# A change to a kernel

A Trainium2 kernel in Tile for eight cores. Each change is traced through the code before it is run; then its result is given, and at the end why.

## The inputs

From the reference program:

~~~python
D_MODEL = 1024
BATCH = 1
SEQ = 1024
DEPTH = 1
D_MIX = D_MODEL
A_HEADS = 8
A_HEAD_DIM = 64
D_A = A_HEADS * A_HEAD_DIM
B_GROUPS = 8
B_GROUP_DIM = 64
D_B = B_GROUPS * B_GROUP_DIM
D_IN = 2 * D_A + D_B
CHUNK = 128
N_EXPERTS = 64
TOP_K = 8
N_EXPERT_GROUPS = 8
TOPK_GROUPS = 4
D_EXPERT = 256
D_SHARED = 256
ROUTED_SCALE = 2.5
EXPERT_BLOCK = 128
EPS = 1e-6
kernel_name = "hybrid_sgu_fnet_moe_encoder"
_drawn_inputs = setup_float32
def setup_float32(seed: int = 0) -> dict:
    key = jax.random.key(0)
    ks = jax.random.split(key, 22)
    f32 = jnp.float32
    L = DEPTH
    def nrm(k, shape, scale):
        return jax.random.normal(k, shape, f32) * scale
    return {
        "x": jax.random.normal(ks[0], (BATCH, SEQ, D_MODEL), f32),
        "norm1_g": 1.0 + nrm(ks[1], (L, D_MODEL), 0.01),
        "w_in": nrm(ks[2], (L, D_MODEL, D_IN), D_MODEL ** -0.5),
        "sgu_ln_g": 1.0 + nrm(ks[3], (L, D_A), 0.01),
        "sgu_ln_b": nrm(ks[4], (L, D_A), 0.02),
        "w_spatial": nrm(ks[5], (L, A_HEADS, CHUNK, CHUNK), CHUNK ** -0.5),
        "b_spatial": 1.0 + nrm(ks[6], (L, A_HEADS, CHUNK), 0.01),
        "out_norm_a_g": 1.0 + nrm(ks[7], (L, D_A), 0.01),
        "out_norm_b_g": 1.0 + nrm(ks[8], (L, D_B), 0.01),
        "w_out": nrm(ks[9], (L, D_MIX, D_MODEL), D_MIX ** -0.5),
        "norm2_g": 1.0 + nrm(ks[10], (L, D_MODEL), 0.01),
        "w_router": nrm(ks[11], (L, D_MODEL, N_EXPERTS), D_MODEL ** -0.5),
        "router_bias": nrm(ks[12], (L, N_EXPERTS), 0.01),
        "w_gate": nrm(ks[13], (L, N_EXPERTS, D_MODEL, D_EXPERT), D_MODEL ** -0.5),
        "w_up": nrm(ks[14], (L, N_EXPERTS, D_MODEL, D_EXPERT), D_MODEL ** -0.5),
        "w_down": nrm(ks[15], (L, N_EXPERTS, D_EXPERT, D_MODEL), D_EXPERT ** -0.5),
        "ws_gate": nrm(ks[16], (L, D_MODEL, D_SHARED), D_MODEL ** -0.5),
        "ws_up": nrm(ks[17], (L, D_MODEL, D_SHARED), D_MODEL ** -0.5),
        "ws_down": nrm(ks[18], (L, D_SHARED, D_MODEL), D_SHARED ** -0.5),
        "final_norm_g": 1.0 + nrm(ks[19], (D_MODEL,), 0.01),
    }
def setup_float32(seed=0):
    import zlib
    import numpy as np
    out = dict(_drawn_inputs(seed))
    spreads = {}
    factors = {}
    for name, (base, spread) in spreads.items():
        noise = np.random.default_rng([zlib.crc32(name.encode()), seed]).standard_normal(out[name].shape)
        drawn = base * np.exp(spread * noise) if base else spread * noise
        out[name] = __import__('jax').numpy.asarray(drawn.astype(out[name].dtype))
    for name, factor in factors.items():
        out[name] = (out[name] * factor).astype(out[name].dtype)
    return out
def setup_inputs():
    return {k: jnp.asarray(v).astype(jnp.bfloat16) for k, v in setup_float32(0).items()}
~~~

## The kernel

This version passes the check below.

~~~python
import ml_dtypes
import numpy as np
from concourse import bass, mybir
from concourse.libnrt import PhysicalAddress, get_dma_mask_from_physical, logical_to_physical_core_id
BF = mybir.dt.bfloat16
F16 = mybir.dt.float16
F32 = mybir.dt.float32
I32 = mybir.dt.int32
U32 = mybir.dt.uint32
OP = mybir.AluOpType
AF = mybir.ActivationFunctionType
AX = mybir.AxisListType
ALL = ("core_a", "core_b", "hbm")
G8 = [list(range(8))]
EPS = 1e-6
NB = 2
HC = 128
CAP = NB * HC
CC = HC // 16
def input_shard_spec():
    return {
        "x": (None, ALL, None),
        "w_gate": (None, ALL, None, None),
        "w_up": (None, ALL, None, None),
        "w_down": (None, ALL, None, None),
    }
def _tables():
    bf = ml_dtypes.bfloat16
    k = np.arange(1024)
    ang = 2 * np.pi * ((k[:, None] * k[None, :]) % 1024) / 1024.0
    C, S = np.cos(ang) / 16.0, np.sin(ang) / 16.0
    dft = np.zeros((8, 128, 8, 256), np.float32)
    for c in range(8):
        for t in range(8):
            dft[c, :, t, 0:128] = C[t * 128:(t + 1) * 128, c * 128:(c + 1) * 128]
            dft[c, :, t, 128:256] = S[t * 128:(t + 1) * 128, c * 128:(c + 1) * 128]
    d = np.arange(64)
    a64 = 2 * np.pi * ((d[:, None] * d[None, :]) % 64) / 64.0
    cd = np.kron(np.eye(2), np.cos(a64)) / 16.0
    sd = -np.kron(np.eye(2), np.sin(a64)) / 16.0
    i = np.arange(128)
    ident = np.eye(128)
    upper = (i[:, None] < i[None, :]).astype(np.float32)
    ones = np.ones((128, 128))
    rep = (i[:, None] % 16 == i[None, :] % 16).astype(np.float32)
    cst = np.concatenate([ident, cd, sd, upper, ones, rep], axis=1).astype(np.float16)
    sel = np.zeros((8, 512), np.float32)
    for h in range(8):
        sel[h, h * 64:(h + 1) * 64] = 1
    fc = np.zeros((128, 128), np.float32)
    fc[:, 0:16] = np.arange(16)[None, :]
    tri = (np.arange(8)[None, :] < np.arange(8)[:, None]).astype(np.float32)
    fc[:, 16:80] = tri.reshape(1, 64)
    fc[:, 80:88] = i[:, None] + 128 * np.arange(8)[None, :] + 1
    fc[:, 88:96] = (i[:, None] // 16 == np.arange(8)[None, :])
    fc[:, 96] = 1025 + i
    fc[:, 97] = 1153 + i
    fc[:, 98:114] = np.arange(16)[None, :] - 256
    return dft.astype(np.float16), cst, sel.astype(bf), fc
def kernel(tc, ins, outs):
    nc = tc.nc
    dft_np, cst_np, sel_np, fc_np = _tables()
    dft_d = nc.inline_tensor(dft_np, name="dft_tab")
    cst_d = nc.inline_tensor(cst_np, name="cst_tab")
    sel_d = nc.inline_tensor(sel_np, name="sel_tab")
    fc_d = nc.inline_tensor(fc_np, name="fc_tab")
    part = nc.dram_tensor("part", [1280, 1024], BF)
    dall = nc.dram_tensor("dall", [8, 128, 1024], F16)
    pid = nc.sync.partition_id()
    V, S, T, P, SY = nc.vector, nc.scalar, nc.tensor, nc.gpsimd, nc.sync
    with tc.sbuf_pool(name="sb", bufs=1) as sb, tc.sbuf_pool(name="rot", bufs=2) as rot, \
            tc.psum_pool(name="p1", bufs=4) as p1, tc.psum_pool(name="p2", bufs=2) as p2:
        def b1(shape, dtype=F32, name="b1"):
            return p1.tile(shape, dtype, tag="b1", name=name)
        def b2(shape, dtype=F32, name="b2"):
            return p2.tile(shape, dtype, tag="b2", name=name)
        def st(shape, dtype, name):
            return sb.tile(shape, dtype, name=name)
        ph1 = tc.sbuf_pool(name="ph1", bufs=1)
        ph1p = ph1.__enter__()
        def st1(shape, dtype, name):
            return ph1p.tile(shape, dtype, name=name)
        def expert_tiles(e, pool):
            res = []
            for lst, nm, src, shp in ((wg, "wg", "w_gate", [128, 8, 256]), (wu, "wu", "w_up", [128, 8, 256]),
                                      (wd, "wd", "w_down", [128, 2, 1024])):
                t = pool.tile(shp, BF, name="%s%d" % (nm, e))
                lst.append(t)
                res.append((t, src, e))
            return res
        def load_part(p, after=None):
            big(p[0][:], ins[p[1]][0, p[2]].rearrange("(k p) n -> p k n", p=128), after)
        def load_expert(e, pool, after=None):
            for p in expert_tiles(e, pool):
                load_part(p, after)
        e2w, scat, last_y = [], [], [None]
        paced, depth = [], [3]
        def big(out, in_, after=None):
            d = SY.dma_start(out=out, in_=in_)
            if after is not None:
                tc.add_manual_dep(d.ins, after.ins.name,
                                  mybir.DependencyInfo(mybir.DependencyClass.Sync, mybir.DependencyReason.DATA),
                                  reason="let the exchange go first")
            if len(paced) >= depth[0]:
                tc.add_manual_dep(d.ins, paced[-depth[0]].ins.name,
                                  mybir.DependencyInfo(mybir.DependencyClass.Sync, mybir.DependencyReason.DATA),
                                  reason="pace the loads")
            paced.append(d)
        x = st([128, 1024], BF, "x")
        SY.dma_start(out=x[:], in_=ins["x"][0])
        cst = st([128, 768], F16, "cst")
        S.dma_start(out=cst[:], in_=cst_d[:, :])
        vec = st1([24, 128], BF, "vec")
        S.dma_start(out=vec[0:8, :], in_=ins["norm1_g"][0].rearrange("(k p) -> k p", p=128))
        warm = st([128, 1], F32, "warm")
        V.memset(warm[:], 0.25)
        S.activation(warm[:], warm[:], AF.Gelu)
        zero = st([128, 1024], BF, "zero")
        V.memset(zero[:], 0.0)
        wtile = zero[:, 0:512]
        def warm_pe(n):
            pwm = b1([128, 512])
            for i in range(n):
                T.matmul(pwm[:], lhsT=wtile[:, 0:128], rhs=wtile, start=(i == 0), stop=(i == n - 1))
        warm_pe(14)
        win = st1([128, 8, 1536], BF, "win")
        win_v = ins["w_in"][0].rearrange("(k p) n -> p k n", p=128)
        def load_win(c0):
            for k0 in (0, 4):
                big(win[:, k0:k0 + 4, c0:c0 + 512], win_v[:, k0:k0 + 4, c0:c0 + 512])
        load_win(1024)
        SY.dma_start(out=vec[8:16, :], in_=ins["norm2_g"][0].rearrange("(k p) -> k p", p=128))
        SY.dma_start(out=vec[16:20, :], in_=ins["out_norm_a_g"][0].rearrange("(k p) -> k p", p=128))
        SY.dma_start(out=vec[20:24, :], in_=ins["out_norm_b_g"][0].rearrange("(k p) -> k p", p=128))
        load_win(512)
        rows = st1([1, 3072], BF, "rows")
        SY.dma_start(out=rows[:, 2048:2560], in_=ins["sgu_ln_g"][0:1, :])
        SY.dma_start(out=rows[:, 2560:3072], in_=ins["sgu_ln_b"][0:1, :])
        wsp = st1([128, 8, 128], BF, "wsp")
        SY.dma_start(out=wsp[:], in_=ins["w_spatial"][0].rearrange("h (a b) q -> (h a) b q", b=8))
        sel = st1([8, 512], BF, "sel")
        SY.dma_start(out=sel[:], in_=sel_d[:, :])
        bsp = st1([8, 128], BF, "bsp")
        SY.dma_start(out=bsp[:], in_=ins["b_spatial"][0])
        dft = st1([128, 8, 256], F16, "dft")
        big(dft[:], dft_d[bass.ds(pid, 1)].rearrange("o p t f -> (o p) t f"))
        big(win[:, 0:4, 0:512], win_v[:, 0:4, 0:512])
        wout = st1([128, 8, 1024], BF, "wout")
        wr = st([128, 8, 64], BF, "wr")
        rb = st([128, 64], BF, "rb")
        fc = st([128, 128], F32, "fc")
        wsgu = st([128, 8, 512], BF, "wsgu")
        wsd = st([128, 2, 1024], BF, "wsd")
        wg, wu, wd = [], [], []
        def load_shared(after):
            big(wsgu[:, :, 0:256], ins["ws_gate"][0].rearrange("(k p) n -> p k n", p=128), after)
            big(wsgu[:, :, 256:512], ins["ws_up"][0].rearrange("(k p) n -> p k n", p=128), after)
            big(wsd[:], ins["ws_down"][0].rearrange("(k p) n -> p k n", p=128), after)
        def load_rest(after):
            big(win[:, 4:8, 0:512], win_v[:, 4:8, 0:512], after)
            SY.dma_start(out=rows[:, 0:1024], in_=ins["norm2_g"][0:1, :])
            SY.dma_start(out=rows[:, 1024:2048], in_=ins["final_norm_g"][:].unsqueeze(0))
            wout_v = ins["w_out"][0].rearrange("(k p) n -> p k n", p=128)
            for k0 in (0, 2, 4, 6):
                big(wout[:, k0:k0 + 2, :], wout_v[:, k0:k0 + 2, :])
            SY.dma_start(out=wr[:], in_=ins["w_router"][0].rearrange("(k p) n -> p k n", p=128))
            SY.dma_start(out=rb[:], in_=ins["router_bias"][0].partition_broadcast(128))
            SY.dma_start(out=fc[:], in_=fc_d[:, :])
            for e in range(2):
                load_expert(e, sb)
            e2w.extend(expert_tiles(2, sb))
            load_part(e2w[0])
        gub = [[st([128, CAP], F32, "gu%d%d" % (i, j)) for j in range(2)] for i in range(2)]
        for i in range(2):
            for j in range(2):
                P.memset(gub[i][j][:], 0.0)
        ident = cst[:, 0:128]
        cdm, sdm = cst[:, 128:256], cst[:, 256:384]
        upper, ones, repm = cst[:, 384:512], cst[:, 512:640], cst[:, 640:768]
        identf = st([128, 128], F32, "identf")
        P.tensor_copy(identf[:], ident)
        wrf = st([128, 8, 64], F32, "wrf")
        identb = st([128, 128], BF, "identb")
        V.tensor_copy(identb[:], ident)
        pv = b1([128, 8], BF)
        T.transpose(pv[:], vec[0:8, :], identb[0:8, 0:8])
        gcol = st([128, 24], F32, "gcol")
        g1t = st([128, 8], F32, "g1t")
        V.tensor_copy(g1t[:], pv[:])
        g1c, g2c, gac, gbc = g1t[:], gcol[:, 8:16], gcol[:, 16:20], gcol[:, 20:24]
        mhalf_t = st([128, 1], F32, "mhalf")
        P.memset(mhalf_t[:], -0.5)
        mhalf = mhalf_t[:]
        def rstd_of(ss, n, name):
            r = st([128, 1], F32, name)
            V.tensor_scalar(r[:], ss, 1.0 / n, EPS, OP.mult, OP.add)
            P.tensor_tensor(r[:], r[:], mhalf, OP.pow)
            return r
        junk = st([128, 1024], BF, "junk")
        ss1 = st([128, 1], F32, "ss1")
        S.activation(junk[:], x[:], AF.Square, accum_out=ss1[:])
        r1 = rstd_of(ss1[:], 1024, "r1")
        xs = st1([128, 1024], F16, "xs")
        S.activation(xs[:, 0:512], x[:, 0:512], AF.Copy, scale=r1[:])
        V.tensor_scalar(xs[:, 512:1024], x[:, 512:1024], r1[:], None, OP.mult)
        px = b1([128, 8, 128], F16)
        for k in range(8):
            T.transpose(px[:, k, :], xs[:, k * 128:(k + 1) * 128], ident)
        xT = st1([128, 8, 128], F16, "xT")
        for k0 in (0, 4):
            V.tensor_tensor(xT[:, k0:k0 + 4, :], px[:, k0:k0 + 4, :],
                            g1c[:, k0:k0 + 4].unsqueeze(2).to_broadcast([128, 4, 128]), OP.mult)
        def proj(c0):
            ps = b1([128, 512])
            for k in range(8):
                T.matmul(ps[:], lhsT=xT[:, k, :], rhs=win[:, k, c0:c0 + 512], start=(k == 0), stop=(k == 7))
            return ps
        pz = proj(1024)
        zb = st1([128, 512], F16, "zb")
        S.copy(zb[:, 0:256], pz[:, 0:256])
        zcopy = V.tensor_copy(zb[:, 256:512], pz[:, 256:512])
        load_rest(zcopy)
        zall = st1([128, 8, 512], F16, "zall")
        with tc.collective(replica_groups=G8, shared_outs=[zall[:]], sems=1) as cc:
            (rs,) = cc.sems
            n = cc.remote_dma_broadcast_einops(zall[:], zb[:], remote_sem=rs, repeat="R p f -> S p R f")
            cc.wait_inc(rs, n, acquire=[zall[:]])
        g2r = st([128, 1024], BF, "g2r")
        fg = st([128, 1024], BF, "fg")
        lng = st1([128, 512], BF, "lng")
        lnb = st1([128, 512], BF, "lnb")
        oner = st1([1, 128], BF, "oner")
        V.memset(oner[:], 1.0)
        def row_bcast(i):
            dst = (lng[:], lnb[:], g2r[:, 0:512], g2r[:, 512:1024], fg[:, 0:512], fg[:, 512:1024])[i]
            c0 = (2048, 2560, 0, 512, 1024, 1536)[i]
            pr0 = b1([128, 512])
            T.matmul(pr0[:], lhsT=oner[:], rhs=rows[:, c0:c0 + 512], start=True, stop=True)
            S.copy(dst, pr0[:])
        row_bcast(0)
        row_bcast(1)
        pvv = proj(512)
        v = st1([128, 512], F32, "v")
        S.activation(v[:], pvv[:], AF.Gelu)
        wst = st1([128, 8, 128], BF, "wst")
        pw = b1([128, 8, 128], BF)
        for h_ in range(8):
            T.transpose(pw[:, h_, :], wsp[:, h_, :], identb[:])
        V.tensor_copy(wst[:].rearrange("q h (a b) -> q b h a", b=8), pw[:].rearrange("q b (h a) -> q b h a", h=8))
        pv2 = b1([128, 24], BF)
        T.transpose(pv2[:], vec[:], identb[0:24, 0:24])
        V.tensor_copy(gcol[:], pv2[:])
        bst = st([128, 6], F32, "bst")
        V.bn_stats(bst[:], v[:])
        mv = st([128, 2], F32, "mv")
        V.bn_aggr(mv[:], bst[:])
        rv = st([128, 1], F32, "rv")
        V.tensor_scalar(rv[:], mv[:, 1:2], EPS, None, OP.add)
        P.tensor_tensor(rv[:], rv[:], mhalf, OP.pow)
        vn = st1([128, 512], F32, "vn")
        V.scalar_tensor_tensor(vn[:], v[:], mv[:, 0:1], lng[:], OP.subtract, OP.mult)
        vl = st1([128, 512], F16, "vl")
        V.scalar_tensor_tensor(vl[:], vn[:], rv[:], lnb[:], OP.mult, OP.add)
        ab = st1([128, 4, 256], F16, "ab")
        for j2 in range(2):
            pab = b1([128, 2, 256])
            for jj in range(2):
                j = j2 * 2 + jj
                for t in range(8):
                    T.matmul(pab[:, jj, :], lhsT=zall[:, t, j * 128:(j + 1) * 128], rhs=dft[:, t, :],
                             start=(t == 0), stop=(t == 7))
            if j2 == 0:
                V.tensor_copy(ab[:, 0:2, :], pab[:])
            else:
                S.copy(ab[:, 2:4, :], pab[:])
        pu = proj(0)
        u = st1([128, 512], F16, "u")
        S.activation(u[:], pu[:], AF.Gelu)
        pm = b1([128, 512])
        T.matmul(pm[:], lhsT=bsp[:], rhs=sel[:], start=True, stop=False)
        for h_ in range(8):
            T.matmul(pm[:, h_ * 64:(h_ + 1) * 64], lhsT=wst[:, h_, :], rhs=vl[:, h_ * 64:(h_ + 1) * 64],
                     start=False, stop=(h_ == 7))
        ya = st1([128, 512], F16, "ya")
        V.tensor_tensor(ya[:], pm[:], u[:], OP.mult)
        pya = b1([128, 4, 128], F16)
        for j in range(4):
            T.transpose(pya[:, j, :], ya[:, j * 128:(j + 1) * 128], ident)
        yaT = st1([128, 4, 128], F16, "yaT")
        V.tensor_tensor(yaT[:], pya[:], gac.unsqueeze(2).to_broadcast([128, 4, 128]), OP.mult)
        pyb = b1([128, 4, 128])
        T.matmul(pyb[:], lhsT=cdm, rhs=ab[:, :, 0:128], start=True, stop=False)
        T.matmul(pyb[:], lhsT=sdm, rhs=ab[:, :, 128:256], start=False, stop=True)
        ybT = st1([128, 4, 128], F16, "ybT")
        V.tensor_tensor(ybT[:], pyb[:], gbc.unsqueeze(2).to_broadcast([128, 4, 128]), OP.mult)
        sqb = st1([128, 4, 128], BF, "sqb")
        S.activation(sqb[:], pyb[:], AF.Square)
        ssa = st([128, 1], F32, "ssa")
        S.activation(junk[:, 0:512], ya[:], AF.Square, accum_out=ssa[:])
        ra = rstd_of(ssa[:], 512, "ra")
        h = st([128, 1024], F32, "h")
        po = b2([128, 1024])
        for hf in range(2):
            for j in range(4):
                T.matmul(po[:, hf * 512:(hf + 1) * 512], lhsT=yaT[:, j, :],
                         rhs=wout[:, j, hf * 512:(hf + 1) * 512], start=(j == 0), stop=(j == 3))
            sl = slice(hf * 512, (hf + 1) * 512)
            V.scalar_tensor_tensor(h[:, sl], po[:, sl], ra[:], x[:, sl], OP.mult, OP.add)
        pss = b1([128, 1])
        for j in range(4):
            T.matmul(pss[:], lhsT=sqb[:, j, :], rhs=ones[:, 0:1], start=(j == 0), stop=(j == 3))
        rbn = rstd_of(pss[:], 512, "rbn")
        po2 = b2([128, 1024])
        for hf in range(2):
            for j in range(4):
                T.matmul(po2[:, hf * 512:(hf + 1) * 512], lhsT=ybT[:, j, :],
                         rhs=wout[:, 4 + j, hf * 512:(hf + 1) * 512], start=(j == 0), stop=(j == 3))
        ss2 = st([128, 2], F32, "ss2")
        for hf in range(2):
            sl = slice(hf * 512, (hf + 1) * 512)
            V.scalar_tensor_tensor(h[:, sl], po2[:, sl], rbn[:], h[:, sl], OP.mult, OP.add)
            S.activation(junk[:, sl], h[:, sl], AF.Square, accum_out=ss2[:, hf:hf + 1])
        S.activation(warm[:], ss2[:, 1:2], AF.Sigmoid)
        for i in range(2, 6):
            row_bcast(i)
        P.tensor_copy(wrf[:], wr[:])
        ss2t = st([128, 1], F32, "ss2t")
        V.tensor_tensor(ss2t[:], ss2[:, 0:1], ss2[:, 1:2], OP.add)
        r2 = rstd_of(ss2t[:], 1024, "r2")
        ph1.__exit__(None, None, None)
        ph3 = tc.sbuf_pool(name="ph3", bufs=1)
        fall = ph3.__enter__().tile([128, 8, 1024], BF, name="fall")
        xrp_cm = tc.sbuf_pool(name="xrp", bufs=8)
        xrp = xrp_cm.__enter__()
        ph2 = tc.sbuf_pool(name="ph2", bufs=1)
        ph2p = ph2.__enter__()
        hn16 = st([128, 1024], F16, "hn16")
        for hf in range(2):
            sl = slice(hf * 512, (hf + 1) * 512)
            V.scalar_tensor_tensor(hn16[:, sl], h[:, sl], r2[:], g2r[:, sl], OP.mult, OP.mult)
        gall = st([128, 8, 8], F32, "gall")
        cc_cm = tc.collective(replica_groups=G8, shared_outs=[dall[:], gall[:]], sems=2)
        cc = cc_cm.__enter__()
        s0, s1 = cc.sems
        n0 = cc.remote_dma_broadcast_einops(dall[:].rearrange("r p f -> p r f"), hn16[:],
                                            remote_sem=s0, repeat="R p f -> S p R f")
        hnf = st([128, 8, 128], F32, "hnf")
        hnT = st([128, 8, 128], BF, "hnT")
        for hf in range(2):
            ph = b1([128, 4, 128])
            for j in range(4):
                k = hf * 4 + j
                T.transpose(ph[:, j, :], h[:, k * 128:(k + 1) * 128], identf[:])
            V.tensor_tensor(hnf[:, hf * 4:hf * 4 + 4, :], ph[:],
                            g2c[:, hf * 4:hf * 4 + 4].unsqueeze(2).to_broadcast([128, 4, 128]), OP.mult)
        plg = b1([128, 64])
        for k in range(8):
            T.matmul(plg[:], lhsT=hnf[:, k, :], rhs=wrf[:, k, :], start=(k == 0), stop=(k == 7))
        sc = st([128, 8, 8], F32, "sc")
        S.activation(sc[:].rearrange("p g e -> p (g e)"), plg[:], AF.Sigmoid, scale=r2[:])
        S.activation(warm[:], sc[:, 0, 0:1], AF.Silu)
        bi = st([128, 8, 8], F32, "bi")
        V.tensor_tensor(bi[:].rearrange("p g e -> p (g e)"), sc[:].rearrange("p g e -> p (g e)"), rb[:], OP.add)
        m8 = st([128, 8, 8], F32, "m8")
        for g in range(8):
            V.max(m8[:, g, :], bi[:, g, :])
        gs = st([128, 8], F32, "gs")
        V.tensor_tensor(gs[:], m8[:, :, 0], m8[:, :, 1], OP.add)
        t4 = st([128, 8], F32, "t4")
        V.max(t4[:], gs[:])
        V.memset(t4[:, 4:8], 3e38)
        rg = st([128, 8], F32, "rg")
        V.match_replace(rg[:], t4[:], gs[:], -3e38)
        V.tensor_scalar(rg[:], rg[:], -2e38, -1e30, OP.is_ge, OP.mult)
        mk = st([128, 8, 8], F32, "mk")
        V.tensor_tensor(mk[:], bi[:], rg[:].unsqueeze(2).to_broadcast([128, 8, 8]), OP.add)
        t8 = st([128, 8], F32, "t8")
        V.max(t8[:], mk[:])
        rep = st([128, 8, 8], F32, "rep")
        V.match_replace(rep[:], t8[:], mk[:], -3e38)
        wt = st([128, 64], F32, "wt")
        wsum = st([128, 1], F32, "wsum")
        V.scalar_tensor_tensor(wt[:], rep[:].rearrange("p g e -> p (g e)"), -2e38,
                               sc[:].rearrange("p g e -> p (g e)"), OP.is_lt, OP.mult, accum_out=wsum[:])
        V.reciprocal(wsum[:], wsum[:])
        gates = st([128, 64], F32, "gates")
        gates_i = V.tensor_scalar(gates[:], wt[:], wsum[:], 2.5, OP.mult, OP.mult)
        n1 = cc.remote_dma_broadcast_einops(gall[:], gates[:], remote_sem=s1,
                                            rearrange="R p (S e) -> S p R e")
        cc.wait_inc(s0, n0, acquire=[dall[:]])
        cc.wait_inc(s1, n1, acquire=[gall[:]])
        cc_cm.__exit__(None, None, None)
        part_v = part[:, :].rearrange("(t p) f -> p t f", p=128)
        depth[0] = 2
        load_part(e2w[1], gates_i)
        load_part(e2w[2], gates_i)
        for t0 in (0, 2, 4, 6, 8):
            big(part_v[:, t0:t0 + 2, :], zero[:].unsqueeze(1).to_broadcast([128, 2, 1024]), gates_i)
        load_expert(3, ph2p)
        msk = st([128, 8, 8], BF, "msk")
        V.tensor_scalar(msk[:], gall[:], 0.0, None, OP.is_gt)
        ppos = b1([128, 8, 8])
        T.matmul(ppos[:], lhsT=upper, rhs=msk[:], start=True, stop=False)
        for t in (0, 1, 2, 4, 5, 6):
            end = 4 if t < 4 else 8
            T.matmul(ppos[:, t + 1:end, :], lhsT=ones,
                     rhs=msk[:, t, :].unsqueeze(1).to_broadcast([128, end - t - 1, 8]),
                     start=False, stop=(t == 6))
        pcnt = b1([1, NB, 8])
        for t in range(8):
            T.matmul(pcnt[:, t // 4, :], lhsT=ones[:, 0:1], rhs=msk[:, t, :], start=(t % 4 == 0), stop=(t % 4 == 3))
        cnt = st([1, 8], I32, "cnt")
        cntf = st([1, 8], I32, "cntf")
        V.tensor_reduce(cntf[:], pcnt[:].rearrange("p b e -> p e b"), AX.X, OP.max)
        most = st([1, 1], I32, "most")
        V.tensor_reduce(most[:], pcnt[:].rearrange("p b e -> p (b e)"), AX.X, OP.max)
        V.tensor_scalar(cnt[:], cntf[:], 1, HC, OP.max, OP.min)
        posi = st([128, 8, 8], I32, "posi")
        V.scalar_tensor_tensor(posi[:], msk[:], -4096.0, ppos[:], OP.mult, OP.add)
        pr = st([128, 8, 8], I32, "pr")
        pq = st([128, 8, 8], I32, "pq")
        V.tensor_scalar(pq[:], posi[:], 4, None, OP.arith_shift_right)
        V.tensor_scalar(pr[:], posi[:], 15, None, OP.bitwise_and)
        oa = st([128, 8, 8, 16], F16, "oa")
        oq = st([128, 8, 8, CC], F16, "oq")
        ob = st([128, 8, 8, 2, CC], F16, "ob")
        io = fc[:, 0:16]
        io2 = fc[:, 98:98 + CC]
        dm = fc[:, 88:96]
        xm = st([128, NB, 8, 2 * CC], F16, "xm")
        gsl = st([128, NB, 8], F32, "gsl")
        vsl = st([128, NB, 8], F32, "vsl")
        sidx = st([128, NB, 8], U32, "sidx")
        tmp = st([128, NB * 8, 2, CC], F32, "tmp")
        gidx = st([128, NB, 8], U32, "gidx")
        emp = st([128, NB, 8], F32, "emp")
        def dispatch(rnd):
            pqr = pq
            if rnd:
                V.tensor_scalar(pqx[:], pq[:], CC * rnd, None, OP.subtract)
                pqr = pqx
            for t0 in (0, 4):
                ts = slice(t0, t0 + 4)
                bc = [128, 4, 8, 16]
                bq = [128, 4, 8, CC]
                V.tensor_tensor(oq[:, ts, :, :], pqr[:, ts, :].unsqueeze(3).to_broadcast(bq),
                                io2.unsqueeze(1).unsqueeze(1).to_broadcast(bq), OP.is_equal)
                P.tensor_tensor(ob[:, ts, :, 1, :], oq[:, ts, :, :],
                                gall[:, ts, :].unsqueeze(3).to_broadcast(bq), OP.mult)
                V.tensor_tensor(oa[:, ts, :, :], pr[:, ts, :].unsqueeze(3).to_broadcast(bc),
                                io.unsqueeze(1).unsqueeze(1).to_broadcast(bc), OP.is_equal)
                for t in range(t0, t0 + 4):
                    S.activation(ob[:, t, :, 0, :], oq[:, t, :, :], AF.Copy, scale=fc[:, 80 + t:81 + t])
            px0 = b1([128, NB, 8, 2 * CC])
            for t in range(8):
                T.matmul(px0[:, t // 4], lhsT=oa[:, t, :, :].rearrange("p e r -> p (e r)"),
                         rhs=ob[:, t, :, :, :].rearrange("p e a c -> p (e a c)"), start=(t % 4 == 0),
                         stop=(t % 4 == 3))
            V.tensor_tensor(xm[:], px0[:], dm.unsqueeze(1).unsqueeze(3).to_broadcast([128, NB, 8, 2 * CC]), OP.mult)
            pidx = b1([128, NB * 8, 2, CC])
            T.matmul(pidx[:], lhsT=repm, rhs=xm[:], start=True, stop=True)
            V.tensor_tensor(tmp[:], pidx[:],
                            dm.unsqueeze(1).unsqueeze(1).to_broadcast([128, NB * 8, 2, CC]), OP.mult)
            V.tensor_reduce(vsl[:].rearrange("p b e -> p (b e)"), tmp[:, :, 0, :], AX.X, OP.add)
            V.tensor_scalar(gidx[:], vsl[:], -1.0, 0.0, OP.add, OP.max)
            V.tensor_reduce(gsl[:].rearrange("p b e -> p (b e)"), tmp[:, :, 1, :], AX.X, OP.add)
            for b in range(NB):
                V.tensor_scalar(emp[:, b, :], vsl[:, b, :], 0.0, fc[:, 96 + b:97 + b], OP.is_equal, OP.mult)
            V.scalar_tensor_tensor(sidx[:], vsl[:], -1.0, emp[:], OP.add, OP.add)
        pqx = st([128, 8, 8], I32, "pqx")
        dispatch(0)
        drows = dall[:].rearrange("r p f -> (r p) f")
        xrs, xgs, hTs, halves, last_g = {}, {}, {}, ([], []), []
        def gather(e, behind=None):
            for b in range(NB):
                xr = xrp.tile([128, 1024], F16, name="xr")
                g_i = P.indirect_dma_start(
                    out=xr[:], out_offset=None, in_=drows,
                    in_offset=bass.IndirectOffsetOnAxis(ap=gidx[:, b, e:e + 1], axis=0))
                if behind is not None:
                    tc.add_manual_dep(g_i.ins, behind.ins.name,
                                      mybir.DependencyInfo(mybir.DependencyClass.NoSync, mybir.DependencyReason.DATA),
                                      reason="the scatter goes first")
                last_g.append(g_i)
                xrs[e, b] = xr
        def turn(e):
            xg = rot.tile([128, 8, CAP], BF, name="xg")
            for b in range(NB):
                xr = xrs.pop((e, b))
                pt = b1([128, 8, 128], F16)
                for k in range(8):
                    T.transpose(pt[:, k, :], xr[:, k * 128:(k + 1) * 128], ident)
                (V.tensor_copy if b == 0 else S.copy)(xg[:, :, b * 128:(b + 1) * 128], pt[:])
            xgs[e] = xg
        def gate_up(e, dyn=True):
            xg = xgs.pop(e)
            hT = rot.tile([128, 2, CAP], BF, name="hT")
            def ts_(ap):
                return ap.shape_from_register(T.shape_register(e)) if dyn else ap
            def ss_(ap):
                return ap.shape_from_register(S.shape_register(e)) if dyn else ap
            for f in range(2):
                pgu = b1([128, 2, CAP])
                for i, w in enumerate((wg, wu)):
                    for k in range(8):
                        T.matmul(ts_(pgu[:, i, :]),
                                 lhsT=w[e][:, k, f * 128:(f + 1) * 128],
                                 rhs=ts_(xg[:, k, :]),
                                 start=(k == 0), stop=(k == 7))
                sgt, upt = gub[f]
                S.activation(ss_(sgt[:]), ss_(pgu[:, 0, :]), AF.Silu)
                S.activation(ss_(upt[:]), ss_(pgu[:, 1, :]), AF.Copy)
                V.tensor_tensor(hT[:, f, :], sgt[:], upt[:], OP.mult)
            hTs[e] = hT
        def down(e):
            hT = hTs.pop(e)
            for b in range(NB):
                pd = b2([128, 1024])
                for hf in range(2):
                    for f in range(2):
                        T.matmul(pd[:, hf * 512:(hf + 1) * 512], lhsT=hT[:, f, b * 128:(b + 1) * 128],
                                 rhs=wd[e][:, f, hf * 512:(hf + 1) * 512], start=(f == 0), stop=(f == 1))
                y = rot.tile([128, 1024], BF, name="y", bufs=4)
                S.activation(y[:, 0:512], pd[:, 0:512], AF.Copy, scale=gsl[:, b, e:e + 1])
                last_y[0] = V.tensor_scalar(y[:, 512:1024], pd[:, 512:1024], gsl[:, b, e:e + 1], None, OP.mult)
                sca = P.indirect_dma_start(out=part[:, :],
                                           out_offset=bass.IndirectOffsetOnAxis(ap=sidx[:, b, e:e + 1], axis=0),
                                           in_=y[:], in_offset=None, compute_op=OP.add)
                scat.append(sca)
                for other in halves[1 - b]:
                    tc.declare_no_dep(sca.ins, other, reason="the halves hold distinct tokens")
                halves[b].append(sca.ins)
        E = mybir.EngineType
        most_v = nc.values_load(most[0:1, 0:1], engines=[E.PE, E.Activation, E.DVE, E.Pool], min_val=0, max_val=512)
        _, counts = nc.values_load_multi_w_load_instructions(
            cnt[0:1, :], engines=[mybir.EngineType.PE, mybir.EngineType.Activation], min_val=1, max_val=HC,
            skip_runtime_bounds_check_because="clamped to 1..HC when written")
        for e in range(8):
            for eng in (T, S):
                eng.move_shape([eng.shape_register(e)], [((1, counts[e]), (HC, NB))])
        for e in range(4):
            gather(e)
        for e in range(4, 8):
            load_expert(e, ph2p, after=last_g[1])
        warm_pe(18)
        turn(0)
        for e in range(8):
            gate_up(e)
            if e + 1 < 8:
                turn(e + 1)
            down(e)
            if e < 4:
                gather(e + 4, scat[-1])
            if e == 4:
                load_shared(scat[-1])
            if e == 0:
                for i in range(8):
                    P.memset(fall[:, i, :], 0.0)
        with tc.If(most_v > HC):
            _, full = nc.values_load_multi_w_load_instructions(
                cntf[0:1, :], engines=[E.PE, E.Activation, E.DVE, E.Pool], min_val=0, max_val=512)
            for rnd in range(1, 512 // HC):
                with tc.If(most_v > HC * rnd):
                    dispatch(rnd)
                    for e in range(8):
                        with tc.If(full[e] > HC * rnd):
                            gather(e)
                            turn(e)
                            gate_up(e, dyn=False)
                            down(e)
        ph2.__exit__(None, None, None)
        tail = tc.sbuf_pool(name="tail", bufs=1)
        tailp = tail.__enter__()
        cuts = (slice(0, 512), slice(512, 768), slice(768, 1024))
        rcv = [tailp.tile([128, 8, c.stop - c.start], BF, name="rcv%d" % i) for i, c in enumerate(cuts)]
        part_s = part[0:1024, :].rearrange("(s p) f -> p s f", p=128)
        with tc.collective(replica_groups=G8, shared_outs=[t[:] for t in rcv], sems=3) as cc:
            for i, c in enumerate(cuts):
                n = cc.remote_dma_broadcast_einops(rcv[i][:], part_s[:, :, c],
                                                   remote_sem=cc.sems[i], rearrange="R p S f -> S p R f")
            for i in range(3):
                cc.wait_inc(cc.sems[i], n, acquire=[rcv[i][:]])
        hnt_i = S.copy(hnT[:], hnf[:])
        tc.add_manual_dep(hnt_i.ins, last_y[0].ins.name,
                          mybir.DependencyInfo(mybir.DependencyClass.Sync, mybir.DependencyReason.DATA),
                          reason="the routed experts first")
        pg = b1([128, 512])
        for k in range(8):
            T.matmul(pg[:], lhsT=hnT[:, k, :], rhs=wsgu[:, k, :], start=(k == 0), stop=(k == 7))
        sg = st([128, 256], F32, "sg")
        S.activation(sg[:], pg[:, 0:256], AF.Silu, scale=r2[:])
        sh = st([128, 256], BF, "sh")
        V.scalar_tensor_tensor(sh[:], pg[:, 256:512], r2[:], sg[:], OP.mult, OP.mult)
        psh = b1([128, 2, 128], BF)
        for f in range(2):
            T.transpose(psh[:, f, :], sh[:, f * 128:(f + 1) * 128], identb[:])
        shT = st([128, 2, 128], BF, "shT")
        V.tensor_copy(shT[:], psh[:])
        ssf = st([128, 3], F32, "ssf")
        pcs = [b1([128, c.stop - c.start]) for c in cuts]
        for i, c in enumerate(cuts):
            T.matmul(pcs[i][:], lhsT=identf[:], rhs=h[:, c], start=True, stop=False)
            for f in range(2):
                T.matmul(pcs[i][:], lhsT=shT[:, f, :], rhs=wsd[:, f, c], start=False, stop=False)
        pwm = b2([128, 512])
        for i in range(14):
            T.matmul(pwm[:], lhsT=wtile[:, 0:128], rhs=wtile, start=(i == 0), stop=(i == 13))
        sst = st([128, 2], F32, "sst")
        for i, c in enumerate(cuts):
            for r in range(8):
                T.matmul(pcs[i][:], lhsT=ident, rhs=rcv[i][:, r, :], start=False, stop=(r == 7))
            S.activation(junk[:, c], pcs[i][:], AF.Square, accum_out=ssf[:, i:i + 1])
            if i == 0:
                V.tensor_scalar(sst[:, 0:1], ssf[:, 0:1], 1.0 / 1024, EPS, OP.mult, OP.add)
            else:
                V.scalar_tensor_tensor(sst[:, (i % 2):(i % 2) + 1], ssf[:, i:i + 1], 1.0 / 1024,
                                       sst[:, 1 - (i % 2):2 - (i % 2)], OP.mult, OP.add)
        rf = sst[:, 0:1]
        P.tensor_tensor(rf, rf, mhalf, OP.pow)
        fin = st([128, 1024], BF, "fin")
        outc = [slice(q * 256, (q + 1) * 256) for q in range(4)]
        for c, src in zip(outc, (pcs[0][:, 0:256], pcs[0][:, 256:512], pcs[1][:], pcs[2][:])):
            V.scalar_tensor_tensor(fin[:, c], src, rf, fg[:, c], OP.mult, OP.mult)
        out_v = outs[0][0].rearrange("(r p) f -> p r f", p=128)
        with tc.collective(replica_groups=G8, shared_outs=[fall[:]], sems=4) as cc:
            for arm in tc.SwitchCoreId([mybir.EngineType.Pool], n=128):
                r = arm.logical % 8
                base = arm.logical - r
                phys = [logical_to_physical_core_id(base + q, arm.node_id_4) for q in range(8)]
                mask = [get_dma_mask_from_physical(p_, phys[0]) for p_ in phys]
                dst = PhysicalAddress.from_phys(phys[0], node_id=arm.node_id_4)
                for q, c in enumerate(outc):
                    cc.remote_dma(fall[:, r, c], fin[:, c], remote_sem=cc.sems[q], pid=dst.pnc,
                                  routing_id=dst.rid, dma_engine_mask=mask[r])
                if r == 0:
                    for q, c in enumerate(outc):
                        cc.wait_inc(cc.sems[q], sum(bin(m).count("1") for m in mask), acquire=[fall[:, :, c]])
        for c in outc:
            SY.dma_start(out=out_v[:, :, c], in_=fall[:, :, c])
        tail.__exit__(None, None, None)
        xrp_cm.__exit__(None, None, None)
        ph3.__exit__(None, None, None)
~~~

## The check

Each version is built for the chip and then run in the instruction-level simulator with its race detector on. The run must end, and the outputs must be finite and agree with the reference within bounds. A version can fail by a data race, a semaphore race, a deadlock, NaN or inf, wrong values, a read of memory that it has not written, or a refusal by the build. The simulator fills memory that was never written with NaN and refuses most reads of bytes that still belong to an earlier tile. Tile gives a tile its slot at its first write; tiles of one tag take their slots in the order in which the code first writes them, while other ready work may be reordered; a deadlock over slots is found when the kernel is built.

## Change 1, to the kernel above

~~~diff
--- before.py
+++ after.py
@@ -65,7 +65,7 @@
     sel_d = nc.inline_tensor(sel_np, name="sel_tab")
     fc_d = nc.inline_tensor(fc_np, name="fc_tab")
     part = nc.dram_tensor("part", [1280, 1024], BF)
-    dall = nc.dram_tensor("dall", [8, 128, 1024], F16)
+    dall = nc.dram_tensor("dall", [8, 128, 1024], BF)
     pid = nc.sync.partition_id()
     V, S, T, P, SY = nc.vector, nc.scalar, nc.tensor, nc.gpsimd, nc.sync
     with tc.sbuf_pool(name="sb", bufs=1) as sb, tc.sbuf_pool(name="rot", bufs=2) as rot, \
@@ -334,7 +334,7 @@
         xrp = xrp_cm.__enter__()
         ph2 = tc.sbuf_pool(name="ph2", bufs=1)
         ph2p = ph2.__enter__()
-        hn16 = st([128, 1024], F16, "hn16")
+        hn16 = st([128, 1024], BF, "hn16")
         for hf in range(2):
             sl = slice(hf * 512, (hf + 1) * 512)
             V.scalar_tensor_tensor(hn16[:, sl], h[:, sl], r2[:], g2r[:, sl], OP.mult, OP.mult)
@@ -473,7 +473,7 @@
         xrs, xgs, hTs, halves, last_g = {}, {}, {}, ([], []), []
         def gather(e, behind=None):
             for b in range(NB):
-                xr = xrp.tile([128, 1024], F16, name="xr")
+                xr = xrp.tile([128, 1024], BF, name="xr")
                 g_i = P.indirect_dma_start(
                     out=xr[:], out_offset=None, in_=drows,
                     in_offset=bass.IndirectOffsetOnAxis(ap=gidx[:, b, e:e + 1], axis=0))
@@ -483,14 +483,22 @@
                                       reason="the scatter goes first")
                 last_g.append(g_i)
                 xrs[e, b] = xr
-        def turn(e):
+        def turn(e, dyn=True):
             xg = rot.tile([128, 8, CAP], BF, name="xg")
+            def ts_(ap):
+                return ap.shape_from_register(T.shape_register(8 + e)) if dyn else ap
             for b in range(NB):
                 xr = xrs.pop((e, b))
-                pt = b1([128, 8, 128], F16)
+                pt = b1([128, 8, 128], BF)
                 for k in range(8):
-                    T.transpose(pt[:, k, :], xr[:, k * 128:(k + 1) * 128], ident)
-                (V.tensor_copy if b == 0 else S.copy)(xg[:, :, b * 128:(b + 1) * 128], pt[:])
+                    T.matmul(ts_(pt[:, k, :]), lhsT=xr[:, k * 128:(k + 1) * 128], rhs=ts_(identb[:]),
+                             start=True, stop=True, is_transpose=True)
+                for eng, copy, k0 in ((V, V.tensor_copy, 0), (S, lambda o, i: S.activation(o, i, AF.Copy), 4)):
+                    dst, src = xg[:, k0:k0 + 4, b * 128:(b + 1) * 128], pt[:, k0:k0 + 4, :]
+                    if dyn:
+                        dst = dst.shape_from_register(eng.shape_register(8 + e))
+                        src = src.shape_from_register(eng.shape_register(16 + e))
+                    copy(dst, src)
             xgs[e] = xg
         def gate_up(e, dyn=True):
             xg = xgs.pop(e)
@@ -533,11 +541,16 @@
         E = mybir.EngineType
         most_v = nc.values_load(most[0:1, 0:1], engines=[E.PE, E.Activation, E.DVE, E.Pool], min_val=0, max_val=512)
         _, counts = nc.values_load_multi_w_load_instructions(
-            cnt[0:1, :], engines=[mybir.EngineType.PE, mybir.EngineType.Activation], min_val=1, max_val=HC,
+            cnt[0:1, :], engines=[E.PE, E.Activation, E.DVE], min_val=1, max_val=HC,
             skip_runtime_bounds_check_because="clamped to 1..HC when written")
         for e in range(8):
+            n_e = (1, counts[e])
             for eng in (T, S):
-                eng.move_shape([eng.shape_register(e)], [((1, counts[e]), (HC, NB))])
+                eng.move_shape([eng.shape_register(e)], [(n_e, (HC, NB))])
+            T.move_shape([T.shape_register(8 + e)], [(n_e,)])
+            for eng in (V, S):
+                eng.move_shape([eng.shape_register(8 + e), eng.shape_register(16 + e)],
+                               [(n_e, (CAP, 4)), (n_e, (128, 4))])
         for e in range(4):
             gather(e)
         for e in range(4, 8):
@@ -565,7 +578,7 @@
                     for e in range(8):
                         with tc.If(full[e] > HC * rnd):
                             gather(e)
-                            turn(e)
+                            turn(e, dyn=False)
                             gate_up(e, dyn=False)
                             down(e)
         ph2.__exit__(None, None, None)
~~~

### Trace

1. The hunks in order.
 - `dall` changes from F16 to BF, DRAM [8,128,1024]; 2 bytes per element stays.
 - `hn16` changes to BF, SBUF [128,1024].
 - `xr` (pool `xrp`, 8 slots) changes to BF.
 - `turn` gains `dyn`; `pt` (tag `b1`) becomes BF; eight `T.transpose` become `T.matmul(..., is_transpose=True)` with register 8+e; the copy of each half is split by k into a Vector part (0 to 3) and a Scalar part (4 to 7), with registers 8+e and 16+e.
 - `counts` is also loaded on DVE; new `move_shape` calls fill registers on T, V and S.
 - The overflow rounds call `turn(e, dyn=False)`.

2. Dtypes along the token path. `V.scalar_tensor_tensor(hn16[:, sl], h..., r2, g2r)` now rounds fp32 to bf16. The broadcast `dall[:]...` from `hn16[:]` has BF at both ends, and the gather from `drows` into `xr` has BF at both ends, so neither DMA casts. The bytes per row remain 2048. Does the earlier rounding lose accuracy? The old path was F16, then `xg`, which is already BF. The new path rounds once to BF at the source and then copies BF to BF. The experts get bf16 inputs in both cases, differing only by double rounding. The router reads `h` through `hnf`, and the shared expert reads `hnT` from `hnf`, so neither uses `hn16`, and top-8 choices do not move.

3. The transposes. Old operands were F16 `xr`, F16 `ident`, F16 `pt`. New operands are BF `xr`, `identb`, BF `pt`. `identb = st([128, 128], BF, "identb")` is in `sb`, which lives to the end, and is written by `V.tensor_copy(identb[:], ident)` early on. TensorE transposes write the input dtype uncast, and the three agree. `pt` is 8*128*2 = 2048 bytes, exactly one bank.

4. Operand roles. The Trainium skill's page on TensorE gives a transpose as `out = in.T @ identity`. Here `lhsT` is the 128 tokens x 128 features of `xr`, and the moving operand is the first n columns of `identb`. Output column j is row j of `xr`, on 128 feature partitions: pt[:, k, 0:n]. For n = 70, columns 0..69 of each k are written. Contraction still covers all 128 rows of `xr`. Are they all written and finite? `gidx` is clamped by `V.tensor_scalar(gidx[:], vsl[:], -1.0, 0.0, OP.add, OP.max)`, so an empty place gathers row 0, and all 128 rows land. Closed by that line.

5. Odd n. The Trainium skill's page on PSUM says a 2-byte transpose writes slots in pairs, and an odd count zeroes the half-word after the last element. Take n = 71: column 70 pairs with column 71, which becomes zero. Slice k starts at byte 256k, word aligned, and an odd n is at most 127, so the spill reaches column 127 at most, within slice k. Could that zero overwrite something live? Columns n and beyond of slice k are not read by the copies, and slice k+1 begins at column 128. It is harmless. `start=True` clears bits over the bank each time, but nothing accumulates in `pt`; a transpose overwrites, so the eight slices stand.

6. The copy shapes. For V and S, register 8+e holds `(n_e, (CAP, 4))`: step 1 count n, step 256 count 4. The destination begins at `xg[:, k0, b*128]`; xg has 256 elements per k, so steps of 256 go from k to k+1. Register 16+e holds `(n_e, (128, 4))`; `pt` has 128 per k. First trip e=0, b=0, k0=0: elements 0..n-1, 256.., 512.., 768... Scalar with k0=4 starts at 1024. Trip b=1 adds 128. Last trip e=7, b=1, k0=4, n=128 ends at 1024+128+768+127 = 2047, the last of the 2048 elements. Nothing passes the end. Registers are 8..15 and 16..23 on V and S, while gate_up uses 0..7; on T they are 0..7 and 8..15. No index is written twice.

7. Does gate_up read unwritten `xg`? `rhs=ts_(xg[:, k, :])` uses register e: `((1, n), (HC, NB))`, that is columns 0..n-1 and 128..128+n-1. `turn` writes just those for each of 8 k, since b=0 and b=1 use the same n. `cntf` is the maximum over both halves, and `cnt` clamps it to 1..128, so one n covers both. The products for `pgu` stay in those columns; `gub` was zeroed by `P.memset(gub[i][j][:], 0.0)`, so columns not written are finite for `hT`. Their gate in `gsl` is zero for empty places. In the overflow rounds both `turn` and `gate_up` take `dyn=False`, so full writes meet full reads. Consistent.

8. Is a column past n needed? An expert's position in a half runs below its count, and n is at least that count unless it exceeds 128, in which case n = 128. All used places are covered.

9. Engines and banks. V and S now both read the one bank of `pt`. A V read together with an S read of a bank is a collision by the Trainium skill's PSUM page. Tile keeps any same-bank pair of two engines in one tensor in sequence, and `pt` is one tile; the release of its `b1` slot waits for both readers. The two writes to `xg` are disjoint in k, and the matmuls wait on both. Reads of bf16 from PSUM are legal on both engines, and the writes go to SBUF.

10. Register writes precede use: the loop of `move_shape` stands before `warm_pe(18)` and `turn(0)`. V's counts come from the widened `engines=[E.PE, E.Activation, E.DVE]`; S and T already had theirs. T's `[(n_e,)]` is a one-dimensional shape for one slice of 128. Whether 24 shape registers per engine fit is not printed, and the Trainium skill does not say; this stays open as a small risk of refusal.

11. Slots. `xg` rotates over two: turn(0), then turn(e+1) after gate_up(e) has been written. The order of first writes is as before, `xr` still takes 8 slots, and `pt` is still one of four `b1` slots. The split copy adds no wait in the other direction, so no cycle forms. The lambda in the tuple is called at once, with `AF.Copy` and no captured loop variable.

12. Weighing. No certain fault appears. The riskiest new access is the shortened read of `xg` against the shortened copies; `T`'s register e and V/S's register 8+e take the same `counts[e]`, which closes it. What remains is builder acceptance of the register-shaped transpose and the number of shape registers. The forecast is a pass.

Verdict before the run: it passes the check (chance of passing: 79 in 100).

### Result

The version passed the check.

## Why change 1 passed

A near version read memory that it had not written, or went out of bounds:

~~~text
concourse.bass_interp.WorkerFailure: Worker process crashed during simulation: 1 (exit code 1), 2 (exit code 1), 3 (exit code 1), 4 (exit code 1), 5 (exit code 1), 6 (exit code 1), 7 (exit code 1), 8 (exit code 1)
Worker 1 raised RuntimeError: Attempt to read data for psum tensor b1_837 (id: 31) accessed memory that's potentially conflicting with
- b1_416 (line 74, id: 21)
(The other workers' errors are in this exception's `raised`, and on stderr.)
~~~

From that version to this one:

~~~diff
--- before.py
+++ after.py
@@ -494,6 +494,10 @@
                     T.matmul(ts_(pt[:, k, :]), lhsT=xr[:, k * 128:(k + 1) * 128], rhs=ts_(identb[:]),
                              start=True, stop=True, is_transpose=True)
-                V.tensor_copy(xg[:, 0:4, b * 128:(b + 1) * 128], pt[:, 0:4, :])
-                S.copy(xg[:, 4:8, b * 128:(b + 1) * 128], pt[:, 4:8, :])
+                for eng, copy, k0 in ((V, V.tensor_copy, 0), (S, lambda o, i: S.activation(o, i, AF.Copy), 4)):
+                    dst, src = xg[:, k0:k0 + 4, b * 128:(b + 1) * 128], pt[:, k0:k0 + 4, :]
+                    if dyn:
+                        dst = dst.shape_from_register(eng.shape_register(8 + e))
+                        src = src.shape_from_register(eng.shape_register(16 + e))
+                    copy(dst, src)
             xgs[e] = xg
         def gate_up(e, dyn=True):
@@ -538,10 +542,14 @@
         most_v = nc.values_load(most[0:1, 0:1], engines=[E.PE, E.Activation, E.DVE, E.Pool], min_val=0, max_val=512)
         _, counts = nc.values_load_multi_w_load_instructions(
-            cnt[0:1, :], engines=[mybir.EngineType.PE, mybir.EngineType.Activation], min_val=1, max_val=HC,
+            cnt[0:1, :], engines=[E.PE, E.Activation, E.DVE], min_val=1, max_val=HC,
             skip_runtime_bounds_check_because="clamped to 1..HC when written")
         for e in range(8):
+            n_e = (1, counts[e])
             for eng in (T, S):
-                eng.move_shape([eng.shape_register(e)], [((1, counts[e]), (HC, NB))])
-            T.move_shape([T.shape_register(8 + e)], [((1, counts[e]),)])
+                eng.move_shape([eng.shape_register(e)], [(n_e, (HC, NB))])
+            T.move_shape([T.shape_register(8 + e)], [(n_e,)])
+            for eng in (V, S):
+                eng.move_shape([eng.shape_register(8 + e), eng.shape_register(16 + e)],
+                               [(n_e, (CAP, 4)), (n_e, (128, 4))])
         for e in range(4):
             gather(e)
~~~

The place that could most easily break is the evacuation of `pt`. The transposes now write only the first `counts[e]` columns of each 128-column slice, through `ts_(pt[:, k, :])` and `T.shape_register(8 + e)`. `pt` rotates through the four slots of tag `b1`, so the columns beyond the count still hold an earlier tile's bytes.

The passing version keeps the reads inside what was written: the source is `pt[:, k0:k0 + 4, :]` shaped by register `16 + e`, filled with `(n_e, (128, 4))`. That gives the same count in each of four slices, 128 elements apart. The destination uses `(n_e, (CAP, 4))`, which is 256 apart in `xg`. `gate_up` then reads `xg` only in the first `counts[e]` columns of each half.

The near version has the same short transposes but copies full slices with `V.tensor_copy(xg[:, 0:4, b * 128:(b + 1) * 128], pt[:, 0:4, :])` and the matching `S.copy`. Its message, a read of a `b1` PSUM tensor "potentially conflicting with" an earlier `b1`, does not name the reading instruction, but the two versions differ only in these copies and in the registers that shape them, so the refused read is a full read of a `pt`. The deciding rule, stated in the check and enforced by that message, is that most reads of bytes still belonging to an earlier tile are refused, such a copy's read of `pt` among them.

The trace in hindsight. The forecast was right. Step 6 decided it with the copy shapes, and step 5 stated that columns from n on "are not read by the copies", the exact property that the near version lacks. The trace argued this chiefly as harmless zero spill and did not name the earlier `b1` tile's bytes as the danger; step 12 called the shortened read of `xg` the riskiest access, while the `pt` read was the sharper one. Step 10 left the number of shape registers open; the result settles that the build accepts them. Step 9 rests on Tile's same-bank ordering, a documented property. Odd-count spill into the slice on a chip was not run.

To carry over. When a PSUM transpose is shortened to a runtime count, check that each evacuating copy reads only that count per slice, with the slice's own step, because the rest of a rotated slot belongs to an earlier tile.
